# A change to a kernel

A Trainium2 kernel in raw Bass for eight cores. Each change is traced through the code before it is run; then its result is given, and at the end why.

## The inputs

From the reference program:

~~~python
D_MODEL = 1024
BATCH = 4
SEQ = 4096
DEPTH = 1
ATTN_HEADS = 4
ATTN_HEAD_DIM = 64
ATTN_WIDTH = ATTN_HEADS * 2 * ATTN_HEAD_DIM
CONV_WIDTH = D_MODEL // 2
CONV_K = 3
Q_BLOCK = 128
NORM_EPS = 1e-6
LAMBDA_PARAM_STD = 0.1
IN_SPLITS = (
    ATTN_WIDTH,
    ATTN_WIDTH,
    ATTN_WIDTH,
    ATTN_WIDTH,
    CONV_WIDTH,
    CONV_WIDTH,
    CONV_WIDTH,
    CONV_WIDTH,
    D_MODEL,
    D_MODEL,
)
IN_COLS = sum(IN_SPLITS)
kernel_name = "hybrid_diffattn_shortconv_gated_merge"
def setup_inputs(seed: int = 0) -> dict:
    key = jax.random.key(seed)
    ks = jax.random.split(key, 16)
    f32 = jnp.float32
    nrm = lambda k, shape, s: jax.random.normal(k, shape, f32) * s
    return {
        "x": nrm(ks[0], (BATCH, SEQ, D_MODEL), 1.0),
        "w_in": nrm(ks[1], (DEPTH, D_MODEL, IN_COLS), D_MODEL ** -0.5),
        "lambda_q1": nrm(ks[2], (DEPTH, ATTN_HEAD_DIM), LAMBDA_PARAM_STD),
        "lambda_k1": nrm(ks[3], (DEPTH, ATTN_HEAD_DIM), LAMBDA_PARAM_STD),
        "lambda_q2": nrm(ks[4], (DEPTH, ATTN_HEAD_DIM), LAMBDA_PARAM_STD),
        "lambda_k2": nrm(ks[5], (DEPTH, ATTN_HEAD_DIM), LAMBDA_PARAM_STD),
        "subln_gain": 1.0 + nrm(ks[6], (DEPTH, 2 * ATTN_HEAD_DIM), 0.02),
        "conv_w": nrm(ks[7], (DEPTH, CONV_K, CONV_WIDTH), CONV_K ** -0.5),
        "w_attn_o": nrm(ks[8], (DEPTH, ATTN_WIDTH, D_MODEL), ATTN_WIDTH ** -0.5),
        "w_conv_o": nrm(ks[9], (DEPTH, CONV_WIDTH, D_MODEL), CONV_WIDTH ** -0.5),
        "b_merge": nrm(ks[10], (DEPTH, 2 * D_MODEL), 0.01),
        "w_out": nrm(ks[11], (DEPTH, D_MODEL, D_MODEL), D_MODEL ** -0.5),
        "g_pre": 1.0 + nrm(ks[12], (DEPTH, D_MODEL), 0.02),
        "g_post": 1.0 + nrm(ks[13], (DEPTH, D_MODEL), 0.02),
    }
~~~

## The kernel

This version passes the check below. Parts that the changes do not touch are left out, as marked.

~~~python
import contextlib
import math
import ml_dtypes
import numpy as np
import concourse.bass as bass
import concourse.mybir as mybir
from concourse.bass_utils import run_bass_kernel_spmd
F32 = mybir.dt.float32
BF16 = mybir.dt.bfloat16
AF = mybir.ActivationFunctionType
ALU = mybir.AluOpType
D = 1024
KC = 8
NT = 4096
NOWN = 2048
NB = 16
EPS = 1e-6
LAM_INIT = 0.8 - 0.6 * math.exp(-0.3 * 0)
SLOPES = [2.0 ** (-8.0 * (i + 1) / 4) for i in range(4)]
# ... lines 20 to 34 stand in the diff
BACKLOG = 3.5
AHEAD_MAX = 0.5
CONV_LAG = 1
TAP_RANK = 5
# ... lines 39 to 50 stand in the diff
    def diag(dl, place=None):
        return [(4 * s + dl, [(qb, qb if place is None else place) for qb in range(dl, 4)], True)]
# ... lines 53 to 59 left out
GROUPS = [(s, h) for one, two in ((3, 0), (2, 1)) for h in range(4) for s in (one, two)]
S_ORDER = [3, 0, 2, 1]
UNITS = []
# ... lines 63 to 66 left out
NG = len(GROUPS)
PIECES = [(n, kds) for n in range(NU) for kds in PIECE_KDS]
# ... lines 69 to 71 left out
    return sum(len(cols) for _, cols, _ in UNITS[n][3])
def exp_calls(p):
    n, kds = PIECES[p]
    _, s, h, segs, _, _ = UNITS[n]
# ... lines 76 to 91 stand in the diff
    for j, cols, dg in segs:
        for k, (qb, cb) in enumerate(cols):
# ... lines 94 to 100 left out
def width(k):
    return 32 if k == NSTAT - 1 else 128 * len(STAT[k])
def deal_blocks():
    order = {"pe": [], "act": [], "dve": [], "pool": []}
    clock = {"pe": 0.0, "act": 0.0, "dve": 0.0, "pool": 0.0}
    lag = {"pe": 0.3, "act": 0.25, "dve": 0.25, "pool": 0.3}
# ... lines 107 to 122 stand in the diff
        end[item] = clock[eng] + lag[eng]
    def when(*items):
        t = 0.0
        for it in items:
            if it not in end:
                return None
# ... lines 129 to 136 stand in the diff
        def offer(rank, item, cost, *need):
            t = when(*need)
# ... lines 139 to 152 stand in the diff
                    t = when(block_in(n))
                    if t is not None:
# ... lines 155 to 210 stand in the diff
            assert now < 1000.0
            continue
        t, rank, item, cost = min(ready, key=lambda c: c[1])
        did(eng, item, cost)
        kind = item[0]
        if kind == "part":
            step[item[1]] += 1
            if item[2] == 3:
                value = item[1] + 1
        elif kind == "value":
            value += 1
        elif kind == "tile":
            tiles.append(item[1])
        else:
# ... lines 225 to 232 stand in the diff
    for h in range(1, 4):
        out += [("k", 1, 3, h)] + [("k", 0, t, h) for t in range(4)] + [("q", 0, t, h) for t in S_ORDER]
# ... lines 235 to 243 left out
def deal():
    order = {"pe": [], "act": [], "dve": [], "pool": []}
    clock = {"pe": 0.0, "act": 0.0, "dve": 0.0, "pool": 0.0}
    lag = {"pe": 0.22, "act": 0.13, "dve": 0.13, "pool": 0.15}
    end = {}
    def did(eng, item, cost):
        order[eng].append(item)
        clock[eng] += cost
        end[item] = clock[eng] + lag[eng]
# ... lines 253 to 267 left out
    nx = {"qk": 0, "av": 0, "exp": 0, "z": 0, "tr": 0, "mask": 0, "comb": 0, "w": 0, "conv": 0}
# ... lines 269 to 313 left out
    while True:
# ... lines 315 to 317 left out
        eng = min(clock, key=lambda k: (clock[k], k))
        now = clock[eng]
        cands = []
# ... lines 321 to 439 left out
        if eng == "act":
# ... lines 441 to 462 left out
            if not ready:
                times = [c[0] for c in cands]
                clock["act"] = max(now + 0.02, min(times + [now + 0.3]))
                continue
            ready.sort(key=lambda c: c[1])
# ... lines 468 to 474 stand in the diff
            elif item[0] == "copy_a":
                raws.pop(0)
                did("act", item, 0.45)
# ... lines 478 to 481 left out
        if eng == "dve":
            for item in vec:
                kind = item[0]
                rank = 5
# ... lines 486 to 595 left out
        for item in pool_q:
# ... lines 597 to 612 left out
        item, cost = ready[0][1:]
# ... lines 614 to 622 left out
        self.engine = engine
        self.seen = {}
    def wait_ge(self, sem, value):
        if self.seen.get(id(sem), 0) < value:
            self.seen[id(sem)] = value
            self.engine.wait_ge(sem, value)
def build_program():
    nc = bass.Bass("TRN2", target_bir_lowering=False)
    def din(name, shape, dt=F32):
        return nc.dram_tensor(name, list(shape), dt, kind="ExternalInput").ap()
    x_perm = din("x_perm", [NT, D])
# ... lines 634 to 656 left out
    for item in order["pe"]:
        if item[0] in ("av", "avm"):
# ... lines 659 to 669 left out
    with contextlib.ExitStack() as st:
        K = 1024
        ARENA_BYTES = 212736
        arena = st.enter_context(nc.sbuf_tensor("arena", [128, ARENA_BYTES // 2], BF16))
        psum = st.enter_context(nc.psum_tensor("psum", [128, 8, 512], F32))
        def reg(off, nbytes, dt):
            assert off + nbytes <= ARENA_BYTES, (off, nbytes)
            a = arena[:, off // 2:(off + nbytes) // 2]
            return a.bitcast(F32) if dt == F32 else a
        def bank(b):
            return psum[:, b, :]
# ... lines 681 to 683 left out
        def take(n):
            nonlocal o
            r = o
            o += (n + 63) // 64 * 64
            return r
        identb = reg(take(256), 256, BF16)
        mask = reg(take(1024), 1024, BF16).rearrange("p (a q) -> p a q", a=4)
        fsc = reg(take(64), 32, F32)
# ... lines 692 to 694 left out
        small = reg(take(512), 512, F32)
        cw = reg(take(48), 48, F32)
        bm = reg(take(64), 64, F32)
        stats = reg(take(1024), 1024, F32)
# ... lines 699 to 705 stand in the diff
        assert g_off + 4160 <= 9 * K + 512
        assert o <= 9 * K + 512, o
        o = 9 * K + 512
        hTo = reg(take(32 * K), 32 * K, BF16).rearrange("p (a b) -> p a b", a=KC)
        hTh = reg(take(512), 512, BF16).rearrange("p (a b) -> p a b", a=KC)
        v_off = take(33280)
        V = reg(v_off, 33280, BF16).rearrange("p (j h e) -> p j h e", j=32, h=4)
        kt_off = take(32 * K)
        KT = [reg(kt_off + h * 8 * K, 8 * K, BF16) for h in range(4)]
# ... lines 715 to 717 left out
        pt_off = take(12 * K)
# ... lines 719 to 724 left out
        PT = [reg(a, 4 * K, BF16).rearrange("p (a q) -> p a q", a=4) for a in (pt_off, pt_off + 4 * K, pt_off + 8 * K, spare_off)[:NPT]]
        late_ring = [take(2 * K), take(2 * K)]
        r0 = o
        take(20 * K)
        hTp = [reg(take(8 * K), 8 * K, BF16).rearrange("p (a b) -> p a b", a=KC) for _ in range(2)]
# ... lines 730 to 742 stand in the diff
        o = r0
        ring = [reg(a, 2 * K, BF16).rearrange("p (a b) -> p a b", a=KC) for a in [take(2 * K) for _ in range(4)] + late_ring]
# ... lines 745 to 761 left out
        ostage = [reg(a, 4 * K, F32) for a in (wz_off, wz_off + 4 * K, sz_off, spare_off)]
# ... lines 763 to 768 stand in the diff
        S_E2 = small[:, 7:8]
        S_NLAM = small[:, 8:9]
        S_NEGH = small[:, 12:16]
        S_R = [small[:, 16 + 8 * i:24 + 8 * i] for i in range(2)]
        S_L = [small[:, 32 + 8 * i:40 + 8 * i] for i in range(2)]
        S_LL = [small[:, 48 + 8 * i:56 + 8 * i] for i in range(2)]
# ... lines 775 to 786 stand in the diff
        d_wk = [sem(f"wk_landed{h}") for h in range(4)]
# ... lines 788 to 793 left out
        d_xres = [sem(f"xres_landed{b}") for b in range(NOS)]
# ... lines 795 to 807 stand in the diff
        s_normed = sem("columns_normed")
        s_vmm = sem("values_summed")
        s_v = sem("values_stored")
        s_kqmm = sem("keys_summed")
        s_kq = sem("keys_stored")
# ... lines 813 to 854 left out
        def x_source(n):
            kd, i = BLOCKS[n]
# ... lines 857 to 869 stand in the diff
            if what == "k":
                c0 = (kd * 4 + t) * 512
                return KT[h][:, c0:c0 + 512]
            return QT[h][:, t * 512:(t + 1) * 512]
# ... lines 874 to 881 left out
        def partner_keys_used(t):
            return max(k for k, x in enumerate(KQ_EARLY) if x[0] == "k" and x[1:3] == (1, t)) + 1
        def sync_program(engine):
# ... lines 885 to 903 stand in the diff
            engine.dma_start(out=cw, in_=cw_d).then_inc(d_const, 16)
# ... lines 905 to 912 stand in the diff
                if n < NB:
                    if n >= NOS:
                        sp.wait_ge(s_oadd, n - NOS + 1)
                    engine.dma_start(out=xres[n % NOS], in_=x_perm[OUT[n] * 128:(OUT[n] + 1) * 128, :]).then_inc(d_xres[n % NOS], 16)
            sp.wait_ge(s_cgate, 16)
            sp.wait_ge(s_out, NSIDE)
            for n in range(NOS):
                residual(n)
            for n in range(NB - 1):
                sp.wait_ge(s_oadd, n + 1)
                engine.dma_start(out=out_own[OUT[n] * 128:(OUT[n] + 1) * 128, :], in_=ostage[n % NOS]).then_inc(d_out[n % NOS], 16)
                residual(n + NOS)
            sp.wait_ge(s_tail, 4)
            i = OUT[NB - 1]
            engine.dma_start(out=out_own[i * 128:(i + 1) * 128, 0:512], in_=ostage[(NB - 1) % NOS][:, 0:512]).then_inc(d_last[0], 16)
            for b in range(NOS):
                sp.wait_ge(d_out[b], 16 * len(range(b, NB - 1, NOS)))
            sp.wait_ge(d_last[0], 16)
# ... lines 931 to 956 stand in the diff
                kd, i = BLOCKS[n]
# ... lines 958 to 960 left out
                for kc in steps:
                    pe.wait_ge(d_wv[kc // 2], 16)
                    h = hTo[:, kc, i * 128:(i + 1) * 128] if kd == 0 else hTp[(i // 4) % 2][:, kc, (i % 4) * 128:(i % 4 + 1) * 128]
                    mm = engine.matmul(bank(value_bank(n)), lhsT=h, rhs=wv[kc // 2][:, kc % 2, :], start=(kc == 0), stop=(kc == KC - 1))
                if kc == KC - 1:
                    mm.then_inc(s_vmm, 1)
            def kq_step(what, kd, t, h, bk, kc):
                if (what, h) in KQ_RING and (what, kd, t, h) in KQ_LATE:
                    w = ring[KQ_RING[what, h]]
                else:
                    w = wk[h] if what == "k" else wq[h]
                rhs = hTo[:, kc, t * 512:(t + 1) * 512] if kd == 0 else hTp[t % 2][:, kc, :]
# ... lines 973 to 995 stand in the diff
                block_ready(n)
            pe.wait_ge(s_v, 2 * NB)
            pe.wait_ge(s_kq, len(KQ_EARLY))
            def scores(p):
                n, kds = PIECES[p]
                _, s, h, segs, _, _ = UNITS[n]
                for what, kd, t, hh in KQ_LATE:
                    if hh == h and (what == "k" or t == s):
                        pe.wait_ge(s_out, side_at["kq", what, kd, t, hh] + 1)
# ... lines 1005 to 1134 left out
            for n in range(NB):
# ... lines 1136 to 1143 left out
                for half in range(2):
                    for j in range(KC):
                        mm = engine.matmul(bank(b0 + half), lhsT=yT[:, j, i * 128:(i + 1) * 128], rhs=wo[:, j, half * 512:(half + 1) * 512],
                                           start=(j == 0), stop=(j == KC - 1))
                    mm.then_inc(s_omm, 1)
# ... lines 1149 to 1186 stand in the diff
            def exponentials(p):
                n = PIECES[p][0]
# ... lines 1189 to 1197 stand in the diff
                slot = tanh_slot(x)
# ... lines 1199 to 1206 left out
                engine.activation(out=tt[slot], in_=bank(SIDE_BANK[i]), func=AF.Tanh, scale=0.5).then_inc(s_tanh, 1)
# ... lines 1208 to 1230 left out
            for n in range(NB - 1):
                b0 = 2 * (n % 4)
                act.wait_ge(s_omm, 2 * n + 2)
                engine.activation(out=junkf.rearrange("p (a n) -> p a n", a=2), in_=psum[:, b0:b0 + 2, :], func=AF.Square,
                                  accum_out=ssf[:, n:n + 1]).then_inc(s_osq, 1)
# ... lines 1236 to 1239 left out
            for half in range(2):
                act.wait_ge(s_omm, 2 * n + half + 1)
                engine.activation(out=junkf[:, half * 512:half * 512 + 512], in_=bank(b0 + half), func=AF.Square,
                                  accum_out=ssf[:, n + half:n + half + 1]).then_inc(s_osq, 1)
            act.wait_ge(s_tail, 3)
            out_root(n)
            act.wait_ge(s_tail, 5)
            i = OUT[n]
# ... lines 1248 to 1294 stand in the diff
                    store_values(item[1])
                if item == ("store", NBLK - 5):
                    ve.wait_ge(d_const, 112)
                    engine.scalar_tensor_tensor(out=lam_t[:, 0:64], in0=lamt[:, 0:64], scalar=1.0, in1=lamt[:, 64:128],
                                                op0=ALU.mult, op1=ALU.mult, accum_out=S_S1).then_inc(s_lamsum, 1)
                    engine.scalar_tensor_tensor(out=lam_t[:, 64:128], in0=lamt[:, 128:192], scalar=1.0, in1=lamt[:, 192:256],
                                                op0=ALU.mult, op1=ALU.mult, accum_out=S_S2).then_inc(s_lamsum, 1)
                    engine.tensor_scalar(out=gainb, in0=gainb, scalar1=float(0.5 * (1.0 - LAM_INIT)), scalar2=None,
                                         op0=ALU.mult).then_inc(s_scaled, 1)
# ... lines 1304 to 1497 left out
            for half in range(2):
                cols = slice(half * 512, half * 512 + 512)
                engine.scalar_tensor_tensor(out=ostage[b][:, cols], in0=ostage[b][:, cols], scalar=rsf[:, n:n + 1], in1=xres[b][:, cols],
                                            op0=ALU.mult, op1=ALU.add).then_inc(s_tail, 1)
        def gpsimd_program(engine):
            po = Once(engine)
# ... lines 1504 to 1547 stand in the diff
                src = w_y[src[1]] if isinstance(src, tuple) else w_chunk[src]
# ... lines 1549 to 1551 left out
            po.wait_ge(s_vmm, 2 * NB)
# ... lines 1553 to 1657 left out
        hi = bf(f)
        lo = bf(f - hi.astype(np.float32))
        per_r.append((mask, f.reshape(128, 8), np.ascontiguousarray(np.stack([hi, lo], axis=3).reshape(128, 16))))
# ... lines 1661 to 1664 left out
        x_perm = np.ascontiguousarray(np.concatenate([xb[r::2], xb[1 - r::2]], axis=0).reshape(NT, D))
# ... lines 1666 to 1672 left out
        in_maps.append(dict(x_perm=x_perm, x_turn=x_turn, x_halo=x_halo, mask=per_r[r][0], fsc=per_r[r][1], fone=per_r[r][2],
                            **shared))
# ... lines 1675 to 1681 left out
~~~

## The check

Each version is built for the chip and then run in the instruction-level simulator with its race detector on. The run must end, and the outputs must be finite and agree with the reference within bounds. A version can fail by a data race, a semaphore race, a deadlock, NaN or inf, wrong values, a read of memory that it has not written, or a refusal by the build. The simulator fills memory that was never written with NaN and refuses most reads of bytes that still belong to an earlier tile.

## Change 1, to the kernel above

~~~diff
--- before.py
+++ after.py
@@ -20,15 +20,14 @@
 NPT = 4
 NZ = 2
 NR = 6
-NX = 10
+NX = 8
+NTOK = 2
 NOS = 4
 FIRST = 4
-FULL = 4
-SINGLE = 12
+SINGLE = 8
 EARLY_TILES = 30
-X_AT = (4.4, 7.0, 10.0, 14.0, 18.0, 21.0, 24.5, 28.0, 31.5, 35.0)
-WEIGHT_AT = {"v": (9.0, 11.5, 14.0, 16.5), "k": (20.0, 23.0, 26.5, 30.0), "q": (33.5, 37.0)}
-RECIPROCAL = 0.0045
+X_AT = (4.6, 9.0, 12.0, 14.5, 19.5, 23.0, 26.5, 30.0)
+WEIGHT_AT = {"v": (9.0, 13.5, 16.0, 18.0), "k": (21.5, 25.0, 28.5, 32.0), "q": (34.0, 38.0)}
 PIECE_KDS = ((0,), (1,))
 Z_AHEAD = 0
 PACE = 0.05
@@ -39,12 +38,29 @@
 JOIN_LEAD = 0.35
 BLOCKS = []
 for t_ in range(4):
-    BLOCKS += [(0, 4 * t_ + d_) for d_ in range(4)] + [(1, 4 * t_ + d_) for d_ in range(4)]
+    BLOCKS += [(1, 4 * t_ + d_) for d_ in range(4)] + [(0, 4 * t_ + d_) for d_ in range(4)]
 BLOCKS.append((2, 0))
 NBLK = len(BLOCKS)
-STAT = [[n] for n in range(SINGLE)] + [[n, n + 1] for n in range(SINGLE, NBLK - 1, 2)] + [[NBLK - 1]]
+OWN = [n for n in range(NBLK) if BLOCKS[n][0] != 1]
+PARTNER = [n for n in range(NBLK) if BLOCKS[n][0] == 1]
+BY_TOKENS = PARTNER[FIRST:]
+HALVED = [n for n in range(NBLK) if n not in BY_TOKENS]
+STAT = [[n] for n in HALVED if n < SINGLE]
+for n_ in HALVED[len(STAT):-1:2]:
+    STAT.append([n_, n_ + 1])
+STAT.append([NBLK - 1])
 STAT_OF = {n: k for k, blocks in enumerate(STAT) for n in blocks}
 NSTAT = len(STAT)
+RAW = [[n] for n in PARTNER[:FIRST]] + [PARTNER[k:k + 2] for k in range(FIRST, len(PARTNER), 2)]
+RAW_OF = {n: k for k, blocks in enumerate(RAW) for n in blocks}
+LOADS = []
+for n_ in range(NX, NBLK):
+    LOADS += [("x", n_)] + [("tokens", n_)] * (n_ in BY_TOKENS)
+NORM_COUNT, normed_ = {}, 0
+for k_ in range(FIRST, NSTAT):
+    normed_ += KC
+    for n_ in STAT[k_]:
+        NORM_COUNT[n_] = normed_
 def group_units(s):
     def full(j):
         return [(j, [(qb, qb) for qb in range(4)], False)]
@@ -76,16 +92,14 @@
     at = {}
     for j, cols, _ in segs:
         for qb, cb in cols:
-            at[cb] = float(SLOPES[h] * 256.0 * (j - (4 * s + qb if h == 0 else 4 * s + 1.5)))
+            at[cb] = (float(SLOPES[h] * 256.0 * (j - (4 * s + qb if h == 0 else 4 * s + 1.5))), j if kds == (1,) else None)
     runs = []
     for cb in sorted(at):
         if runs and runs[-1][1] == cb and runs[-1][2] == at[cb]:
             runs[-1][1] = cb + 1
         else:
             runs.append([cb, cb + 1, at[cb]])
-    if len(runs) == 1:
-        return [(2 * kd, 2 * kd + 2, *runs[0]) for kd in kds]
-    return [(2 * kds[0], 2 * kds[-1] + 2, *r_) for r_ in runs]
+    return [(2 * kds[0], 2 * kds[-1] + 2, c0, c1, *b) for c0, c1, b in runs]
 def av_list(n, kds, masked):
     _, s, h, segs, first, _ = UNITS[n]
     order = []
@@ -107,16 +121,16 @@
     end = {}
     for n in range(NX):
         end["x", n] = X_AT[n]
-    nx = {"square": 0, "hi": FULL, "root": 0, "lo": FULL, "norm": 0, "store": 0, "sum": 0, "tree": FULL, "copy": 0}
+    nx = {"square": 0, "raw": 0, "token": 0, "troot": 0, "root": 0, "norm": FIRST, "scale": 0, "store": 0, "spread": 0, "tree": 0, "copy": 0}
     step = {n: 0 for n in range(FIRST)}
-    must = [("k", 0, 0, 0)]
+    must = []
     for t in range(4):
-        must += [("k", 0, t, 0)] * (t > 0) + [("q", 0, t, 0)] + [("k", 1, t, h) for h in range(4) if t < 3 or h == 0]
+        must += [("k", 1, t, h) for h in range(4) if t < 3 or h == 0] + [("k", 0, t, 0), ("q", 0, t, 0)]
     more = [x for t in range(4) for x in [("k", 0, t, h) for h in range(1, 4)] + [("q", 0, t, 1)]]
     tiles = []
     value = 0
     def chunk(x):
-        return 2 * x[2] + x[1]
+        return 2 * x[2] + 1 - x[1]
     def did(eng, item, cost):
         order[eng].append(item)
         clock[eng] = round(clock[eng] + cost, 6)
@@ -129,8 +143,18 @@
             t = max(t, end[it])
         return t
     def block_in(n):
-        return ("norm", STAT_OF[n])
-    while nx["norm"] < NSTAT or value < NBLK - 1 or len(tiles) < EARLY_TILES or nx["copy"] < len(tiles) or nx["store"] < NBLK - 1:
+        return ("raw", RAW_OF[n]) if n in RAW_OF else ("norm", STAT_OF[n])
+    free = {("tokens", n): 0.0 for n in BY_TOKENS[:NTOK]}
+    queue = list(LOADS)
+    last = [X_AT[-1]]
+    def freed(item):
+        free[item] = clock[eng] + lag[eng]
+        while queue and queue[0] in free:
+            x = queue.pop(0)
+            last[0] = max(last[0] + 2.0, free[x] + 3.5)
+            end[x] = last[0]
+    while (nx["norm"] < NSTAT or value < NBLK - 1 or len(tiles) < EARLY_TILES or nx["copy"] < len(tiles) or nx["store"] < NBLK - 1
+           or nx["raw"] < len(RAW)):
         eng = min(clock, key=lambda k: (clock[k], k))
         now = clock[eng]
         cands = []
@@ -139,14 +163,11 @@
             if t is not None:
                 cands.append((t, rank, item, cost))
         if eng == "pe":
-            mm = 0.2158 * (2 if now < 13.0 else 1)
-            k = nx["sum"]
+            mm = 0.2158 * (2 if now < 16.0 else 1)
+            k = nx["spread"]
             if k < NSTAT:
-                need = [("root", k - 2)] if k >= 2 else []
-                if k < FULL:
-                    offer(0, ("sum", k), 8 * mm, ("square", k), *need)
-                else:
-                    offer(0, ("sum", k), width(k) / 1200.0 + 0.1, ("lo", k), *need)
+                need = [("root" if k - 2 < FIRST else "norm", k - 2)] if k >= 2 else []
+                offer(0, ("spread", k), 0.6 if k < FIRST else width(k) / 600.0 + 0.1, *[("tree", n) for n in STAT[k]], *need)
             for n in range(FIRST):
                 q = step[n]
                 if q < 4 and all(step[m] > q or (m > n and step[m] >= 0) for m in range(n)):
@@ -155,56 +176,67 @@
                         cands.append((max(t, WEIGHT_AT["v"][q]), 1 + n, ("part", n, q), 2 * mm))
             n = value
             if FIRST <= n < NBLK - 1:
-                offer(10 * STAT_OF[n // 4 * 4] + 8, ("value", n), 8 * mm + 0.05, block_in(n), ("store", n - 2))
+                offer(40 * (n // 4) + 8, ("value", n), 8 * mm + 0.05, block_in(n), ("store", n - 2))
             if value >= FIRST and len(tiles) < EARLY_TILES:
                 for rank, x in [(0, x) for x in must if x not in tiles] + [(1000, x) for x in more if x not in tiles]:
                     c = chunk(x)
                     need = [block_in(n) for n in range(4 * c, 4 * c + 4)]
                     if len(tiles) >= 4:
                         need.append(("copy", len(tiles) - 4))
-                    else:
+                    elif len(tiles) >= 2:
                         need.append(("store", FIRST - 1))
                     left = EARLY_TILES - len(tiles) - sum(1 for y in must if y not in tiles)
                     t = when(*need)
                     if t is not None and (rank == 0 or left > 0):
-                        cands.append((max(t, WEIGHT_AT[x[0]][x[3]]), rank + 10 * STAT_OF[4 * c] + 9, ("tile", x), 8 * mm + 0.05))
+                        cands.append((max(t, WEIGHT_AT[x[0]][x[3]]), rank + 40 * c + 9, ("tile", x), 8 * mm + 0.05))
         elif eng == "act":
-            n = nx["square"]
-            if n < NBLK:
-                need = [("x", n)]
-                if n >= 2:
-                    need.append(("sum", n - 2) if n - 2 < FULL else ("tree", n - 2))
-                offer(2, ("square", n), 1.01 if n < NBLK - 1 else 0.4, *need)
-            k = nx["hi"]
-            if k < NSTAT:
-                offer(1, ("hi", k), 0.11 + width(k) / 1200.0, ("tree", STAT[k][-1]), ("sum", k - 2))
             k = nx["root"]
             if k < NSTAT:
-                offer(0, ("root", k), 0.11 + width(k) / 1200.0, ("sum", k), *([("norm", k - 2)] if k >= 2 else []))
+                offer(0, ("root", k), 0.3 if k < FIRST else 0.21 + width(k) / 1200.0, ("spread", k), *([("norm", k - 2)] if k >= FIRST + 2 else []))
             k = nx["copy"]
             if k < len(tiles):
-                offer(1.5, ("copy", k), 0.54, ("tile", tiles[k]))
+                offer(1, ("copy", k), 0.55, ("tile", tiles[k]))
+            k = nx["raw"]
+            if k < len(RAW):
+                need = [("x", n) for n in RAW[k]]
+                i = BLOCKS[RAW[k][0]][1]
+                if i >= 8:
+                    t2 = i // 4 - 2
+                    need += [("value", n) if n >= FIRST else ("part", n, 3) for n in range(8 * t2, 8 * t2 + 4)]
+                    need += [("tile", x) for x in must if x[0:3] == ("k", 1, t2)]
+                offer(3 + 10 * RAW[k][0], ("raw", k), KC * (0.15 + 128 * len(RAW[k]) / 1200.0), *need)
+            n = nx["square"]
+            if n < len(HALVED):
+                need = [("x", HALVED[n])]
+                if n >= 2:
+                    need.append(("tree", HALVED[n - 2]))
+                offer(2 + 10 * HALVED[n] - 40 * (n >= FIRST), ("square", HALVED[n]), 1.06 if HALVED[n] < NBLK - 1 else 0.4, *need)
+            n = nx["troot"]
+            if n < len(BY_TOKENS):
+                offer(0.5, ("troot", BY_TOKENS[n]), 0.3, ("token", BY_TOKENS[n]))
+            n = nx["token"]
+            if n < len(BY_TOKENS):
+                offer(4 + 10 * BY_TOKENS[n], ("token", BY_TOKENS[n]), 1.06, ("tokens", BY_TOKENS[n]))
         elif eng == "dve":
-            k = nx["lo"]
-            if k < NSTAT:
-                offer(0, ("lo", k), 0.13 + width(k) / 960.0, ("hi", k), ("sum", k - 2))
+            n = nx["scale"]
+            if n < len(PARTNER):
+                m = PARTNER[n]
+                offer(0, ("scale", m), 0.45, ("root", STAT_OF[m]) if m in STAT_OF else ("troot", m))
             n = nx["store"]
             if n < NBLK - 1:
-                offer(1, ("store", n), 0.72, ("part", n, 3) if n < FIRST else ("value", n))
+                need = [("scale", n)] if n in RAW_OF else []
+                offer(1, ("store", n), 0.72, ("part", n, 3) if n < FIRST else ("value", n), *need)
             k = nx["norm"]
             if k < NSTAT:
-                need = [("root", k)]
-                kd, i = BLOCKS[STAT[k][0]]
-                if kd == 1 and i >= 8:
-                    t2 = i // 4 - 2
-                    need += [("value", n) if n >= FIRST else ("part", n, 3) for n in range(8 * t2 + 4, 8 * t2 + 8)]
-                    need += [("tile", x) for x in must if x[0:3] == ("k", 1, t2)]
-                offer(2, ("norm", k), 0.2 + width(k) * RECIPROCAL + KC * (0.062 + width(k) / 960.0), *need)
+                offer(2, ("norm", k), 0.2 + width(k) * 0.0073 + KC * (0.13 + width(k) / 960.0), ("root", k))
         else:
             n = nx["tree"]
-            if n < NBLK:
-                k = STAT_OF[n]
-                offer(0, ("tree", n), 2.6 if n < NBLK - 1 else 1.0, ("square", n), *([("lo", k - 4)] if k >= FULL + 4 else []))
+            if n < len(HALVED):
+                need = [("square", HALVED[n])]
+                k = STAT_OF[HALVED[n]]
+                if k >= 4:
+                    need.append(("spread", k - 4))
+                offer(0, ("tree", HALVED[n]), 2.7 if HALVED[n] < NBLK - 1 else 1.0, *need)
         ready = [c for c in cands if c[0] <= now]
         if not ready:
             clock[eng] = round(max(now + 0.02, min([c[0] for c in cands] + [now + 0.3])), 6)
@@ -225,8 +257,14 @@
             nx[kind] += 1
         if kind == "norm":
             for n in STAT[item[1]]:
-                if n + NX < NBLK:
-                    end["x", n + NX] = max(end["x", n + NX - 1] + 1.9, end[item] + 3.5)
+                freed(("x", n + NX))
+        elif kind == "raw":
+            for n in RAW[item[1]]:
+                freed(("x", n + NX))
+        elif kind == "token":
+            r = nx["token"] - 1 + NTOK
+            if r < len(BY_TOKENS):
+                freed(("tokens", BY_TOKENS[r]))
     return order, tiles
 def late_tiles(early):
     out = []
@@ -468,7 +506,7 @@
             item = ready[0][2]
             if item[0] == "exp":
                 nx["exp"] += 1
-                did("act", item, sum(0.117 + (a1 - a0) * (c1 - c0) * 128 / 1200.0 for a0, a1, c0, c1, _ in exp_calls(item[1])))
+                did("act", item, sum(0.117 + (a1 - a0) * (c1 - c0) * 128 / 1200.0 for a0, a1, c0, c1, _, _ in exp_calls(item[1])))
                 n = PIECES[item[1]][0]
                 if n in MASKED and item[1] == PIECES_OF[n][-1]:
                     vec.append(("mask", n))
@@ -699,7 +737,7 @@
         hpair = reg(take(128), 128, F32).rearrange("p (b n) -> p b n", b=NB)
         hcc = reg(take(128), 128, F32)
         gcol = reg(take(64), 32, F32)
-        onesb = reg(take(256), 256, BF16)
+        take(256)
         g_off = take(4 * K)
         gpost = reg(g_off, 4 * K, F32)
         raw = reg(g_off, 4160, F32).rearrange("p (m q e) -> p m q e", m=2, q=4)
@@ -730,13 +768,12 @@
         wk = [reg(take(2 * K), 2 * K, BF16).rearrange("p (a b) -> p a b", a=KC) for _ in range(4)]
         wq = [reg(take(2 * K), 2 * K, BF16).rearrange("p (a b) -> p a b", a=KC) for _ in range(2)]
         wv = [reg(take(2 * K), 2 * K, BF16).rearrange("p (a b) -> p a b", a=2) for _ in range(4)]
-        xr = reg(pt_off, 40 * K, F32).rearrange("p (n a b) -> p n a b", n=NX, a=KC)
+        xr = reg(pt_off, 32 * K, F32).rearrange("p (n a b) -> p n a b", n=NX, a=KC)
+        xtok = [reg(pt_off + (32 + 4 * i) * K, 4 * K, F32) for i in range(NTOK)]
         assert pt_off + 40 * K <= r0 + 13 * K
         squares = [reg(qt_off + (2 + i) * 4 * K, 4 * K, F32) for i in range(2)]
         sums = [reg(kt_off + a, K, F32) for a in (15 * K, 23 * K, 31 * K, 11 * K)]
         roots = [reg(r0 + (15 + i) * K, K, F32) for i in range(2)]
-        rms = [reg(r0 + (17 + i) * K, K, F32) for i in range(2)]
-        sum_hi, sum_lo = [[reg(take(512), 512, BF16) for _ in range(2)] for _ in range(2)]
         lam_t = reg(r0 + 19 * K + 512, 512, F32)
         onesf = reg(r0 + 19 * K, 512, F32)
         assert o <= ARENA_BYTES, o
@@ -763,6 +800,7 @@
         xres = [reg(side_off + i * 4 * K, 4 * K, F32) for i in range(NOS)]
         junkf = reg(pt_off, 2 * K, BF16)
         S_EPSD = small[:, 0:1]
+        S_EPS64 = small[:, 1:2]
         S_S1 = small[:, 4:5]
         S_S2 = small[:, 5:6]
         S_E1 = small[:, 6:7]
@@ -775,12 +813,17 @@
         S_SS = [small[:, 64 + 4 * i:68 + 4 * i] for i in range(2)]
         S_MS = [small[:, 72 + 4 * i:76 + 4 * i] for i in range(2)]
         S_RS = [small[:, 80 + 4 * i:84 + 4 * i] for i in range(2)]
+        ssp = stats[:, 0:16]
+        sdp = stats[:, 16:32]
+        rk = stats[:, 32:48]
+        fscn = stats[:, 48:112]
         ssf = stats[:, 120:152]
         sdf = stats[:, 152:168]
         rsf = stats[:, 168:184]
         def sem(name):
             return st.enter_context(nc.semaphore("s_" + name))
         d_x = [sem(f"x_landed{b}") for b in range(NX)]
+        d_xtok = [sem(f"tokens_landed{i}") for i in range(NTOK)]
         d_gcol = sem("gain_landed")
         d_fsc = sem("fsc_landed")
         d_wv = [sem(f"wv_landed{q}") for q in range(4)]
@@ -795,13 +838,15 @@
         d_out = [sem(f"out_stored{b}") for b in range(NOS)]
         d_last = [sem(f"last_stored{b}") for b in range(2)]
         s_eps = sem("eps_set")
-        s_onesb = sem("ones_set")
         s_onesf = sem("wide_ones_set")
         s_square = sem("block_squared")
         s_level = sem("square_sums_halved")
         s_sum = sem("square_sums")
-        s_hi = sem("sums_rounded")
-        s_lo = sem("sums_rest")
+        s_raw = sem("columns_gained")
+        s_token = sem("tokens_squared")
+        s_troot = sem("token_roots")
+        s_rk = sem("token_reciprocals")
+        s_scale = sem("token_scales")
         s_sqmm = sem("sums_spread")
         s_root = sem("sums_root")
         s_recip = sem("sums_reciprocal")
@@ -857,13 +902,14 @@
             return x_halo if kd == 2 else x_turn[kd * 16 + i]
         def tokens_of(n):
             return 32 if BLOCKS[n][0] == 2 else 128
-        def normed(n):
-            return KC * (STAT_OF[n] + 1)
-        def wait_sums(queue, n):
-            if n < FULL:
-                queue.wait_ge(s_sqmm, n + 1)
+        def wait_block(queue, n):
+            if n in RAW_OF:
+                queue.wait_ge(s_raw, KC * (RAW_OF[n] + 1))
             else:
-                queue.wait_ge(s_sum, n - FULL + 1)
+                queue.wait_ge(s_normed, NORM_COUNT[n])
+        def value_scale(n):
+            kd, i = BLOCKS[n]
+            return fscn[:, 4 * i:4 * i + 4] if kd == 1 else fsc[:, 0:4]
         def x_landed(n):
             return 16 * (n // NX + 1)
         def kq_dst(what, kd, t, h):
@@ -885,19 +931,32 @@
             sp = Once(engine)
             def x_load(n):
                 if n >= NX:
-                    sp.wait_ge(s_normed, normed(n - NX))
+                    wait_block(sp, n - NX)
+                    if n - NX in HALVED:
+                        sp.wait_ge(s_square, HALVED.index(n - NX) + 1)
                 w = KC * tokens_of(n)
                 engine.dma_start(out=xr[:, n % NX, :, :].rearrange("p a b -> p (a b)")[:, 0:w], in_=x_source(n)).then_inc(d_x[n % NX], 16)
+            def token_load(n):
+                r = BY_TOKENS.index(n)
+                i = BLOCKS[n][1]
+                if r >= NTOK:
+                    sp.wait_ge(s_token, r - NTOK + 1)
+                engine.dma_start(out=xtok[r % NTOK], in_=x_perm[NOWN + i * 128:NOWN + (i + 1) * 128, :]).then_inc(d_xtok[r % NTOK], 16)
             x_load(0)
             engine.dma_start(out=gcol, in_=gpre_d).then_inc(d_gcol, 16)
             engine.dma_start(out=fsc, in_=fsc_d).then_inc(d_fsc, 16)
             x_load(1)
+            sp.wait_ge(d_wv[0], 16)
             x_load(2)
-            sp.wait_ge(d_wv[0], 16)
             x_load(3)
             sp.wait_ge(d_wv[2], 16)
-            for n in range(4, NX):
-                x_load(n)
+            x_load(4)
+            sp.wait_ge(d_wk[0], 16)
+            x_load(5)
+            sp.wait_ge(d_wk[1], 16)
+            x_load(6)
+            sp.wait_ge(d_wk[2], 16)
+            x_load(7)
             engine.dma_start(out=fone, in_=fone_d).then_inc(d_const, 16)
             engine.dma_start(out=mask, in_=mask_d.rearrange("p (a q) -> p a q", a=4)).then_inc(d_const, 16)
             engine.dma_start(out=lamt, in_=lamv.partition_broadcast(128)).then_inc(d_const, 16)
@@ -905,8 +964,11 @@
             engine.dma_start(out=bm, in_=bm_d).then_inc(d_const, 16)
             engine.dma_start(out=gainb, in_=gsub.partition_broadcast(128)).then_inc(d_const, 16)
             engine.dma_start(out=identb, in_=identb_d).then_inc(d_const, 16)
-            for n in range(NX, NBLK):
-                x_load(n)
+            for kind, n in LOADS:
+                if kind == "x":
+                    x_load(n)
+                else:
+                    token_load(n)
             sp.wait_ge(s_comb, 4 * NG)
             engine.dma_start(out=gpost, in_=gpost_d.partition_broadcast(128)).then_inc(d_gpost, 16)
             def residual(n):
@@ -931,26 +993,21 @@
             sp.wait_ge(d_last[1], 16)
         def tensor_program(engine):
             pe = Once(engine)
-            def sums_of_block(n):
-                pe.wait_ge(s_onesf, 1)
-                pe.wait_ge(s_square, n + 1)
-                if n >= 2:
-                    pe.wait_ge(s_root, n - 1)
-                for kc in range(KC):
-                    mm = engine.matmul(bank(n % 2)[:, 0:128], lhsT=onesf, rhs=squares[n % 2][:, kc * 128:(kc + 1) * 128],
-                                       start=(kc == 0), stop=(kc == KC - 1))
-                mm.then_inc(s_sqmm, 1)
             def sums_spread(k):
                 w = sum(tokens_of(n) for n in STAT[k])
-                pe.wait_ge(s_onesb, 1)
-                pe.wait_ge(s_hi, k - FULL + 1)
-                pe.wait_ge(s_lo, k - FULL + 1)
-                if k >= 2:
+                pe.wait_ge(s_onesf, 1)
+                pe.wait_ge(s_sum, HALVED.index(STAT[k][-1]) + 1)
+                if k >= FIRST + 2:
+                    pe.wait_ge(s_normed, KC * (k - 1 - FIRST))
+                elif k >= 2:
                     pe.wait_ge(s_root, k - 1)
-                engine.matmul(bank(k % 2)[:, 0:w], lhsT=onesb, rhs=sum_hi[k % 2][:, 0:w], start=True, stop=False)
-                engine.matmul(bank(k % 2)[:, 0:w], lhsT=onesb, rhs=sum_lo[k % 2][:, 0:w], start=False, stop=True).then_inc(s_sqmm, 1)
+                if k < FIRST:
+                    mm = engine.matmul(bank(k % 2)[:, 0:1], lhsT=sums[k % 4][:, 0:128], rhs=onesf[:, 0:1], start=True, stop=True)
+                else:
+                    mm = engine.matmul(bank(k % 2)[:, 0:w], lhsT=onesf, rhs=sums[k % 4][:, 0:w], start=True, stop=True)
+                mm.then_inc(s_sqmm, 1)
             def block_ready(n):
-                pe.wait_ge(s_normed, normed(n))
+                wait_block(pe, n)
             def value_bank(n):
                 return 2 + n if n < FIRST else 2 + n % 2
             def values(n, steps=range(KC)):
@@ -973,23 +1030,23 @@
                 return engine.matmul(bank(bk), lhsT=w[:, kc, :], rhs=rhs, start=(kc == 0), stop=(kc == KC - 1))
             tile = 0
             for item in BLOCK_ORDER["pe"]:
-                if item[0] == "sum":
-                    (sums_of_block if item[1] < FULL else sums_spread)(item[1])
+                if item[0] == "spread":
+                    sums_spread(item[1])
                 elif item[0] == "part":
                     values(item[1], range(2 * item[2], 2 * item[2] + 2))
                 elif item[0] == "value":
                     values(item[1])
                 else:
                     what, kd, t, h = item[1]
-                    if tile < 4:
+                    if 2 <= tile < 4:
                         pe.wait_ge(s_v, FIRST)
                     if tile >= 4:
                         pe.wait_ge(s_kq, tile - 3)
                     pe.wait_ge((d_wk if what == "k" else d_wq)[h], 16)
-                    for b in range(8 * t + 4 * kd, 8 * t + 4 * kd + 4):
+                    for b in range(8 * t + 4 - 4 * kd, 8 * t + 8 - 4 * kd):
                         block_ready(b)
                     for kc in range(KC):
-                        mm = kq_step(what, kd, t, h, 4 + tile % 4, kc)
+                        mm = kq_step(what, kd, t, h, 4 + (tile + 2) % 4, kc)
                     mm.then_inc(s_kqmm, 1)
                     tile += 1
             for n in range(NBLK):
@@ -1149,38 +1206,61 @@
         def scalar_program(engine):
             act = Once(engine)
             def square(n):
-                if n >= NBLK:
-                    return
                 w = KC * tokens_of(n)
+                r = HALVED.index(n)
                 act.wait_ge(d_x[n % NX], x_landed(n))
-                if n >= 2:
-                    wait_sums(act, n - 2)
-                engine.activation(out=squares[n % 2][:, 0:w], in_=xr[:, n % NX, :, :].rearrange("p a b -> p (a b)")[:, 0:w],
+                if r >= 2:
+                    act.wait_ge(s_sum, r - 1)
+                engine.activation(out=squares[r % 2][:, 0:w], in_=xr[:, n % NX, :, :].rearrange("p a b -> p (a b)")[:, 0:w],
                                   func=AF.Square).then_inc(s_square, 1)
-            def round_sums(k):
-                w = sum(tokens_of(n) for n in STAT[k])
-                wait_sums(act, STAT[k][-1])
-                act.wait_ge(s_sqmm, k - 1)
-                engine.copy(out=sum_hi[k % 2][:, 0:w], in_=sums[k % 4][:, 0:w]).then_inc(s_hi, 1)
+            def gain_columns(k):
+                n0, nb = RAW[k][0], len(RAW[k])
+                i = BLOCKS[n0][1]
+                act.wait_ge(d_gcol, 16)
+                for n in RAW[k]:
+                    act.wait_ge(d_x[n % NX], x_landed(n))
+                if i >= 8:
+                    act.wait_ge(s_kqmm, partner_keys_used(i // 4 - 2))
+                    act.wait_ge(s_vmm, 8 * (i // 4 - 2) + 4)
+                for kc in range(KC):
+                    dst = hTp[(i // 4) % 2][:, kc, (i % 4) * 128:(i % 4 + nb) * 128].rearrange("p (a b) -> p a b", b=128)
+                    engine.activation(out=dst, in_=xr[:, n0 % NX:n0 % NX + nb, kc, :], func=AF.Copy, scale=gcol[:, kc:kc + 1]).then_inc(s_raw, 1)
+            def square_tokens(n):
+                r, i = BY_TOKENS.index(n), BLOCKS[n][1]
+                act.wait_ge(d_xtok[r % NTOK], 16 * (r // NTOK + 1))
+                engine.activation(out=xtok[r % NTOK], in_=xtok[r % NTOK], func=AF.Square, accum_out=ssp[:, i:i + 1]).then_inc(s_token, 1)
+            def token_root(n):
+                r, i = BY_TOKENS.index(n), BLOCKS[n][1]
+                act.wait_ge(s_eps, 3)
+                act.wait_ge(s_token, r + 1)
+                engine.activation(out=sdp[:, i:i + 1], in_=ssp[:, i:i + 1], func=AF.Sqrt, bias=S_EPS64, scale=64.0 / D).then_inc(s_troot, 1)
             def root(k):
                 w = sum(tokens_of(n) for n in STAT[k])
-                act.wait_ge(s_eps, 1)
+                act.wait_ge(s_eps, 3)
                 act.wait_ge(s_sqmm, k + 1)
-                if k >= 2:
-                    act.wait_ge(s_recip, k - 1)
+                if k < FIRST:
+                    i = BLOCKS[STAT[k][0]][1]
+                    engine.activation(out=sdp[:, i:i + 1], in_=bank(k % 2)[:, 0:1], func=AF.Sqrt, bias=S_EPS64, scale=64.0 / D).then_inc(s_root, 1)
+                    return
+                if k >= FIRST + 2:
+                    act.wait_ge(s_recip, k - 1 - FIRST)
                 engine.activation(out=roots[k % 2][:, 0:w], in_=bank(k % 2)[:, 0:w], func=AF.Sqrt, bias=S_EPSD, scale=1.0 / D).then_inc(s_root, 1)
             for item in BLOCK_ORDER["act"]:
                 if item[0] == "square":
                     square(item[1])
-                elif item[0] == "hi":
-                    round_sums(item[1])
+                elif item[0] == "raw":
+                    gain_columns(item[1])
+                elif item[0] == "token":
+                    square_tokens(item[1])
+                elif item[0] == "troot":
+                    token_root(item[1])
                 elif item[0] == "root":
                     root(item[1])
                 else:
                     tile = item[1]
                     what, kd, t, h = KQ_EARLY[tile]
                     act.wait_ge(s_kqmm, tile + 1)
-                    engine.copy(out=kq_dst(what, kd, t, h), in_=bank(4 + tile % 4)).then_inc(s_kq, 1)
+                    engine.copy(out=kq_dst(what, kd, t, h), in_=bank(4 + (tile + 2) % 4)).then_inc(s_kq, 1)
             act.wait_ge(s_lamsum, 2)
             engine.activation(out=S_E1, in_=S_S1, func=AF.Exp).then_inc(s_lamexp, 1)
             engine.activation(out=S_E2, in_=S_S2, func=AF.Exp).then_inc(s_lamexp, 1)
@@ -1189,9 +1269,9 @@
                 act.wait_ge(s_score, p + 1)
                 if n >= NPT:
                     act.wait_ge(s_av, unit_rank[n - NPT])
-                for a0, a1, c0, c1, bias in exp_calls(p):
+                for a0, a1, c0, c1, bias, j in exp_calls(p):
                     ins = engine.activation(out=PT[n % NPT][:, a0:a1, c0 * 128:c1 * 128], in_=psum[:, a0:a1, c0 * 128:c1 * 128],
-                                            func=AF.Exp, bias=bias, scale=0.125)
+                                            func=AF.Exp, bias=bias, scale=0.125 if j is None else rk[:, j:j + 1])
                 ins.then_inc(s_prob, 1)
             def side_tanh(i):
                 x = SIDES[i]
@@ -1248,47 +1328,48 @@
             engine.dma_start(out=out_own[i * 128:(i + 1) * 128, 512:1024], in_=ostage[n % NOS][:, 512:1024]).then_inc(d_last[1], 16)
         def vector_program(engine):
             ve = Once(engine)
-            def rest_of_sums(k):
-                w = sum(tokens_of(n) for n in STAT[k])
-                ve.wait_ge(s_hi, k - FULL + 1)
-                ve.wait_ge(s_sqmm, k - 1)
-                engine.tensor_tensor(out=sum_lo[k % 2][:, 0:w], in0=sums[k % 4][:, 0:w], in1=sum_hi[k % 2][:, 0:w], op=ALU.subtract).then_inc(s_lo, 1)
             def norm(k):
                 w = sum(tokens_of(n) for n in STAT[k])
-                nt, n0 = tokens_of(STAT[k][0]), STAT[k][0]
+                n0 = STAT[k][0]
                 kd, i = BLOCKS[n0]
                 ve.wait_ge(s_root, k + 1)
-                engine.reciprocal(out=rms[k % 2][:, 0:w], in_=roots[k % 2][:, 0:w]).then_inc(s_recip, 1)
-                ve.wait_ge(s_recip, k + 1)
+                rms = bank(k % 2)[:, 256:256 + w]
+                engine.reciprocal(out=rms, in_=roots[k % 2][:, 0:w]).then_inc(s_recip, 1)
+                ve.wait_ge(s_recip, k + 1 - FIRST)
                 ve.wait_ge(d_gcol, 16)
-                if kd == 1 and i >= 8:
-                    ve.wait_ge(s_kqmm, partner_keys_used(i // 4 - 2))
-                    ve.wait_ge(s_vmm, 8 * (i // 4 - 2) + 8)
                 for kc in range(KC):
-                    if kd == 0:
-                        dst = hTo[:, kc, i * 128:i * 128 + w]
-                    elif kd == 1:
-                        dst = hTp[(i // 4) % 2][:, kc, (i % 4) * 128:(i % 4) * 128 + w]
-                    else:
-                        dst = hTh[:, kc, :]
                     if kd == 2:
+                        dst, in1 = hTh[:, kc, :], rms
                         src = xr[:, n0 % NX, :, :].rearrange("p a b -> p (a b)")[:, kc * 32:kc * 32 + 32]
                     else:
+                        dst = hTo[:, kc, i * 128:i * 128 + w].rearrange("p (a b) -> p a b", b=128)
                         src = xr[:, n0 % NX:n0 % NX + len(STAT[k]), kc, :]
-                        dst = dst.rearrange("p (a b) -> p a b", b=128)
-                    in1 = rms[k % 2][:, 0:w] if kd == 2 else rms[k % 2][:, 0:w].rearrange("p (a b) -> p a b", b=128)
+                        in1 = rms.rearrange("p (a b) -> p a b", b=128)
                     engine.scalar_tensor_tensor(out=dst, in0=src, scalar=gcol[:, kc:kc + 1], in1=in1, op0=ALU.mult,
                                                 op1=ALU.mult).then_inc(s_normed, 1)
+            def scale_tokens(n):
+                r, i = PARTNER.index(n), BLOCKS[n][1]
+                if r < FIRST:
+                    ve.wait_ge(s_root, r + 1)
+                else:
+                    ve.wait_ge(s_troot, r - FIRST + 1)
+                engine.reciprocal(out=rk[:, i:i + 1], in_=sdp[:, i:i + 1]).then_inc(s_rk, 1)
+                ve.wait_ge(s_rk, r + 1)
+                ve.wait_ge(d_fsc, 16)
+                engine.tensor_scalar(out=value_scale(n), in0=fsc[:, 4:8], scalar1=rk[:, i:i + 1], scalar2=8.0, op0=ALU.mult,
+                                     op1=ALU.mult).then_inc(s_scale, 1)
             def store_values(n):
                 kd, i = BLOCKS[n]
                 ve.wait_ge(d_fsc, 16)
                 ve.wait_ge(s_vmm, n + 1)
-                fb = fsc[:, kd * 4:kd * 4 + 4].unsqueeze(2).broadcast_to([128, 4, 128])
+                if kd == 1:
+                    ve.wait_ge(s_scale, PARTNER.index(n) + 1)
+                fb = value_scale(n).unsqueeze(2).broadcast_to([128, 4, 128])
                 engine.tensor_tensor(out=V[:, kd * 16 + i, :, 0:128], in0=bank(2 + n if n < FIRST else 2 + n % 2).rearrange("p (h e) -> p h e", h=4), in1=fb,
                                      op=ALU.mult).then_inc(s_v, 1)
             for item in BLOCK_ORDER["dve"]:
-                if item[0] == "lo":
-                    rest_of_sums(item[1])
+                if item[0] == "scale":
+                    scale_tokens(item[1])
                 elif item[0] == "norm":
                     norm(item[1])
                 else:
@@ -1504,44 +1585,48 @@
             engine.memset(S_EPSD, EPS).then_inc(s_eps, 1)
             engine.memset(S_NEGH, -0.5).then_inc(s_eps, 1)
             engine.memset(onesf, 1.0).then_inc(s_onesf, 1)
-            engine.memset(onesb, 1.0).then_inc(s_onesb, 1)
+            engine.memset(S_EPS64, 64.0 * EPS).then_inc(s_eps, 1)
             po.wait_ge(d_x[0], 16)
             for q in range(4):
                 engine.dma_start(out=wv[q], in_=w_wide[0][:, q * 1024:(q + 1) * 1024].rearrange("p (a b) -> p a b", a=2)).then_inc(d_wv[q], 16)
             def halve_squares(n):
                 w = tokens_of(n)
-                sq = squares[n % 2]
+                r = HALVED.index(n)
+                sq = squares[r % 2]
                 k = STAT_OF[n]
                 c0 = 128 * (n - STAT[k][0])
-                n0 = n - FULL
-                po.wait_ge(s_square, n + 1)
+                po.wait_ge(s_square, r + 1)
                 engine.tensor_tensor(out=sq[:, 0:4 * w], in0=sq[:, 0:4 * w], in1=sq[:, 4 * w:8 * w], op=ALU.add).then_inc(s_level, 1)
-                po.wait_ge(s_level, 2 * n0 + 1)
+                po.wait_ge(s_level, 2 * r + 1)
                 engine.tensor_tensor(out=sq[:, 0:2 * w], in0=sq[:, 0:2 * w], in1=sq[:, 2 * w:4 * w], op=ALU.add).then_inc(s_level, 1)
-                po.wait_ge(s_level, 2 * n0 + 2)
-                if k >= FULL + 4:
-                    po.wait_ge(s_lo, k - FULL - 3)
+                po.wait_ge(s_level, 2 * r + 2)
+                if k >= 4:
+                    po.wait_ge(s_sqmm, k - 3)
                 engine.tensor_tensor(out=sums[k % 4][:, c0:c0 + w], in0=sq[:, 0:w], in1=sq[:, w:2 * w], op=ALU.add).then_inc(s_sum, 1)
             def key_weight(h):
                 engine.dma_start(out=wk[h], in_=w_chunk[4 + h].rearrange("p (a b) -> p a b", a=KC)).then_inc(d_wk[h], 16)
             def query_weight(h):
                 engine.dma_start(out=wq[h], in_=w_chunk[h].rearrange("p (a b) -> p a b", a=KC)).then_inc(d_wq[h], 16)
-            key_weight(0)
-            for n in range(FULL, NBLK):
-                if n < FULL + 3:
-                    po.wait_ge(d_x[n], 16)
-                    key_weight(n - FULL + 1)
-                elif n < FULL + 5:
-                    po.wait_ge(d_x[n], 16)
-                    query_weight(n - FULL - 3)
+            for r, n in enumerate(HALVED):
+                if r in (2, 3):
+                    po.wait_ge(d_wv[2 * r - 3], 16)
+                    key_weight(r - 2)
+                elif r in (4, 5):
+                    po.wait_ge(d_wk[r - 4], 16)
+                    key_weight(r - 2)
+                elif r in (6, 7):
+                    po.wait_ge(d_wk[r - 4], 16)
+                    query_weight(r - 6)
                 halve_squares(n)
-                if n == 12:
+                if r == 10:
                     po.wait_ge(d_const, 112)
                     for kd in range(2):
                         engine.tensor_copy(out=V[:, kd * 16:kd * 16 + 16, :, 128:130],
                                            in_=fone[:, kd * 8:kd * 8 + 8].rearrange("p (h e) -> p h e", h=4).unsqueeze(1).broadcast_to(
                                                [128, 16, 4, 2])).then_inc(s_ones, 1)
-            po.wait_ge(s_normed, KC * NSTAT)
+            po.wait_ge(s_raw, KC * len(RAW))
+            po.wait_ge(s_token, len(BY_TOKENS))
+            po.wait_ge(s_normed, KC * (NSTAT - FIRST))
             engine.dma_start(out=wz, in_=w_wide[1].rearrange("p (a b) -> p a b", a=KC)).then_inc(d_wz, 16)
             def weight(w):
                 src = w_order[w]
~~~

### Trace

1. Hunks in order.
- Constants: `NX` 10→8, `NTOK = 2`, `SINGLE = 8`, `FULL` gone, times re-tuned.
- Tables: partner blocks first in each chunk; `HALVED`, `STAT`, `RAW`, `LOADS`, `NORM_COUNT`.
- `exp_calls`: a key block index joins each call.
- `deal_blocks`: new item kinds and needs.
- `deal`: unpacks six fields.
- Memory: `onesb`, `rms`, `sum_hi`, `sum_lo` gone; `xr` 32 KiB, `xtok` 8 KiB.
- Small columns: `S_EPS64`, `ssp`, `sdp`, `rk`, `fscn`; new semaphores.
- SP: gated first loads, token loads.
- PE: one spread matmul per group; tile banks shifted by two.
- ACT: `gain_columns`, `square_tokens`, `token_root`, short `root`, exp scale from `rk`.
- DVE: rms in PSUM, `scale_tokens`, scaled value stores.
- Pool: all halved blocks go through the tree; weight loads re-gated; final waits replaced.

2. Tables by hand. Partner blocks are 0-3, 8-11, 16-19, 24-27; own are 4-7, 12-15, 20-23, 28-31, and 32 is the halo. `BY_TOKENS` has 12 entries. `HALVED` is 0-7, 12-15, 20-23, 28-32, 21 entries. `STAT` is [0]..[7], then `HALVED[8:-1:2]` = 12, 14, 20, 22, 28, 30 as pairs, then [32]: `NSTAT` = 15. Every pair is two consecutive own blocks. `NORM_COUNT` is 8 for block 4, 32 for 7, 40 for 12 and 13, 88 for 32. `RAW` has four singles and six pairs. Pair starts are even, so `n0 % NX + nb` never exceeds 8.

3. Is the mathematics kept? `sdp` = sqrt(64·ss/D + 64·EPS), so `rk` is rstd/8. The exp takes `scale=rk[:, j:j+1]` where the other half takes 0.125: the factor is rstd for that key token, and keys sit on partitions in `psum[:, a0:a1, ...]`. `scale_tokens` gives `fsc[:, 4:8]`·rk·8, the second half of `fsc`, which is what `kd*4` selected. The ones columns of V keep only `fone`, so the denominator takes no rstd, as it should. Partner-half runs are now keyed on (bias, j), so two partner key blocks never share one scale. `j` is the block within a half and `rk` is indexed by the partner's `i`, both 0-15. The product holds.

4. Token sums. For k < 4, `lhsT=sums[k % 4][:, 0:128], rhs=onesf[:, 0:1]` yields one sum per token, on partitions. `sdp[:, i]` has i = k. For later partner blocks, `x_perm` rows 2048+128i are squared with `accum_out=ssp[:, i:i+1]`. `x_perm`'s second half is `xb[1 - r::2]`, the partner. Both paths give [128,1]. `ssp`, `sdp`, `rk`, `fscn` take columns 0-111 of `stats`; `ssf` starts at 120.

5. Squares and tree. `square` index r uses `squares[r%2]` after `s_sum` ≥ r-1, meaning index r-2 is finished. r=2 waits 1, r=20 waits 19. Levels wait 2r+1 and 2r+2, matching two increments per block with the count starting at block 0. `sums[k%4]` waits `s_sqmm` ≥ k-3, which is spread k-4. Each of these Pool-to-Pool reads has its semaphore.

6. Banks 0 and 1 now carry PE writes, ACT reads and DVE's `rms = bank(k % 2)[:, 256:256 + w]`. Could PE enter while DVE reads? Spread k for k ≥ 6 waits `KC * (k - 1 - FIRST)`: k=6 waits 8, exactly norm 4; k=14 waits 72, norms 4-12. Spreads 4 and 5 wait `s_root` 3 and 4, where the earlier bank users are short roots with no DVE access. ACT root k follows spread k, so it follows norm k-2; norm k follows root k. Any two engines on one of these banks are ordered, which the Trainium skill's PSUM page demands per bank and quadrant, even for disjoint columns. The DVE write is fp32, and the multiply takes one tensor from PSUM and one from SBUF, which is legal.

7. `roots[k%2]`: root k ≥ 6 waits `s_recip` ≥ k-5, the reciprocal of k-2. `ve.wait_ge(s_recip, k + 1 - FIRST)` matches a count that starts at k=4.

8. Tile banks. First values use 2-5. Tiles 0 and 1 take 6 and 7 with no wait, 2 and 3 take 4 and 5 after `s_v` ≥ 4, tile 4 returns to 6 after `s_kq` ≥ 1. The ACT copy uses the same formula. Block ranges: kd=1 gives 8t..8t+3, kd=0 gives 8t+4..8t+7, agreeing with `BLOCKS`.

9. X slots. `x_load(8)` waits `s_raw` ≥ 8 and `s_square` ≥ 1, both readers of slot 0. `x_load(12)` waits `NORM_COUNT[4]` = 8, and that norm follows the square through root, spread and sum. `x_load(16)` waits raw group 4, the only reader of block 8. `x_load(32)` waits `RAW_OF[24]` and expects count 16·5, after loads 0, 8, 16, 24, 32. `xtok` r ≥ 2 waits `s_token` ≥ r-1; its landed count is 16·(r//2+1).

10. `hTp` reuse at i=8: `s_vmm` ≥ 4 covers values 0-3; at i=12, ≥ 12 covers 8-11. Partner keys of tiles 0 and 1 are all in `must`, so `partner_keys_used` covers every reader.

11. Can startup deadlock? `x_load(5)` waits `wk[0]`, which Pool issues at r=2 after trees 0 and 1. `x_load(6)` needs `wk[1]`, after tree 2. `x_load(7)` needs `wk[2]`, after tree 3. Trees 0-3 need x 0-3, already issued. `wk[3]` needs tree 4, `wq[0]` tree 5, `wq[1]` tree 6; those need x 4-6 and only spreads up to 2. The model places tiles on `wk[3]` no earlier than 32 and on `wq` from 34, while x4-x6 land at 19.5-26.5 with squares at low rank. No cycle shows.

12. Does the dealt order leave out a real need? Raw, norm, store, scale, troot, spread and tree each list what the code waits for. One gap: `x_load(n)` for partner 0-3 also needs the square, while the model frees at raw. Squares 0-3 depend only on trees 0 and 1 and early x, and x8 lands past 30 in the model, so the gap closes no loop.

13. `sums[3]` at `kt_off + 11K` lies under key tile (0,3,1). `must` has 21 tiles; the nine others go lowest rank first: four of t=0, four of t=1, then (k,0,2,1), which ends at 11K. The other sums lie under (1,3,h), h ≥ 1, never early.

14. Is `rk` ordered before ACT's exp, which never waits `s_rk`? Store 27 waits `s_scale` ≥ 16, each scale waits `s_rk`; PE waits `s_v` ≥ 32 before scores and ACT waits `s_score`. Closed. PT over `xr`: `block_ready` for all 33 blocks precedes scores, including the halo's 88.

15. Pool's `wz` load waits `KC * len(RAW)` = 80, `s_token` ≥ 12, `s_normed` ≥ 88; totals match the increments. `s_eps` reaches 3 in all. `d_const` still reaches 112, issued before any wait on trees past 7. `AF.Copy` with a [128,1] scale is within what an ACTIVATE takes. Space shrinks, and `xr` plus `xtok` fill the same 40 KiB. Left-out lines could still name `FULL`, `onesb` or the old `s_normed` total; nothing printed does.

16. No fault appeared. The riskiest new access is the DVE reciprocal in a bank PE reuses, closed by `pe.wait_ge(s_normed, KC * (k - 1 - FIRST))`; next is ACT's read of `rk`, closed through `s_scale`, `s_v` and `s_score`. The forecast is a pass, with leftover doubt in hidden users of the removed names and in the hidden late-tile tables.

Verdict before the run: it passes the check (chance of passing: 82 in 100).

### Result

The version passed the check.

## Why change 1 passed

A near version deadlocked:

~~~text
DeadlockException: Deadlock detected!
simulate(): machine quiescent with 5 timeline(s) still parked — deadlock:
  Core 0: SP waits for ACT, ACT waits for SP.
  Core 0: SP is stuck at I-84 (EventSemaphore, just before kernel.py:941): s_tokens_squared (Sem150) is 1 and must be >= 2. ACT I-321 (Activation, kernel.py:1227) would add 1, but comes 7 instructions after I-314, where ACT is stuck; 10 more instructions would add to it.
  Core 0: ACT is stuck at I-314 (EventSemaphore, just before kernel.py:1210): s_x_landed4 (Sem104) is 16 and must be >= 32. SP I-88 (DMACopy, kernel.py:935) would add 16, but comes 4 instructions after I-84, where SP is stuck; 2 more instructions would add to it.
[cut]
~~~

From that version to this one (the hunks that bear on the fault; one other is left out):

~~~diff
--- before.py
+++ after.py
@@ -55,4 +54,7 @@
 RAW = [[n] for n in PARTNER[:FIRST]] + [PARTNER[k:k + 2] for k in range(FIRST, len(PARTNER), 2)]
 RAW_OF = {n: k for k, blocks in enumerate(RAW) for n in blocks}
+LOADS = []
+for n_ in range(NX, NBLK):
+    LOADS += [("x", n_)] + [("tokens", n_)] * (n_ in BY_TOKENS)
 NORM_COUNT, normed_ = {}, 0
 for k_ in range(FIRST, NSTAT):
@@ -120,6 +122,4 @@
     for n in range(NX):
         end["x", n] = X_AT[n]
-    for r in range(NTOK):
-        end["tokens", BY_TOKENS[r]] = TOKENS_AT[r]
     nx = {"square": 0, "raw": 0, "token": 0, "troot": 0, "root": 0, "norm": FIRST, "scale": 0, "store": 0, "spread": 0, "tree": 0, "copy": 0}
     step = {n: 0 for n in range(FIRST)}
@@ -145,10 +145,13 @@
     def block_in(n):
         return ("raw", RAW_OF[n]) if n in RAW_OF else ("norm", STAT_OF[n])
-    free, loaded = {}, [NX]
-    def next_x(n):
-        free[n + NX] = clock[eng] + lag[eng] + 3.5
-        while loaded[0] < NBLK and loaded[0] in free:
-            end["x", loaded[0]] = max(end["x", loaded[0] - 1] + 2.0, free[loaded[0]])
-            loaded[0] += 1
+    free = {("tokens", n): 0.0 for n in BY_TOKENS[:NTOK]}
+    queue = list(LOADS)
+    last = [X_AT[-1]]
+    def freed(item):
+        free[item] = clock[eng] + lag[eng]
+        while queue and queue[0] in free:
+            x = queue.pop(0)
+            last[0] = max(last[0] + 2.0, free[x] + 3.5)
+            end[x] = last[0]
     while (nx["norm"] < NSTAT or value < NBLK - 1 or len(tiles) < EARLY_TILES or nx["copy"] < len(tiles) or nx["store"] < NBLK - 1
            or nx["raw"] < len(RAW)):
@@ -255,12 +258,12 @@
         if kind == "norm":
             for n in STAT[item[1]]:
-                next_x(n)
+                freed(("x", n + NX))
         elif kind == "raw":
             for n in RAW[item[1]]:
-                next_x(n)
+                freed(("x", n + NX))
         elif kind == "token":
             r = nx["token"] - 1 + NTOK
             if r < len(BY_TOKENS):
-                end["tokens", BY_TOKENS[r]] = max(end["tokens", BY_TOKENS[r - 1]] + 2.0, end[item] + 3.5)
+                freed(("tokens", BY_TOKENS[r]))
     return order, tiles
 def late_tiles(early):
@@ -962,7 +965,8 @@
             engine.dma_start(out=gainb, in_=gsub.partition_broadcast(128)).then_inc(d_const, 16)
             engine.dma_start(out=identb, in_=identb_d).then_inc(d_const, 16)
-            for n in range(NX, NBLK):
-                x_load(n)
-                if n in BY_TOKENS:
+            for kind, n in LOADS:
+                if kind == "x":
+                    x_load(n)
+                else:
                     token_load(n)
             sp.wait_ge(s_comb, 4 * NG)
~~~

The easiest place to break was the join between SP's single issue order and ACT's dealt order. `token_load(11)` (r = 3) waits `s_token` ≥ 2, and `x_load(12)` stands behind it in the program.

The near version's message shows that cycle. SP is stuck at `s_tokens_squared` 1, needing 2. ACT is stuck at `s_x_landed4` 16, needing 32, which is `square(12)` in slot 12 % 8 = 4. ACT's second token square comes later on ACT. There SP already interleaved the loads, but `next_x` gave `end["x", 12]` from the x chain alone, and tokens had their own times. The model could therefore place `square(12)` ahead of the second `square_tokens`.

In this version `LOADS` drives both sides. `while queue and queue[0] in free:` gives no load an end time until every load before it in SP's list is free. `("tokens", 11)` is freed only by the second token item, so `("x", 12)` has no time before that and `square(12)` must be dealt after it. The remaining token and x waits follow the same way, except the `s_square` waits of `x_load(8)` to `x_load(11)`: the model frees those slots at the raw item alone, the gap that step 12 of the trace names and argues closes no loop.

The deciding rule, that a queue parked on a wait issues nothing behind it, is shown by the message. That the model must follow SP's order comes from the code.

On a chip. No chip run of this version is shown, and a pass in the simulator leaves that open.

The trace in hindsight. The forecast was right. The reasons are incomplete, though: step 12 compared each item's needs with the code's waits but never set SP's load order against the model, and step 9 checked each load's wait alone. The `queue` over `LOADS`, which keeps ACT and SP from blocking each other, was not examined; step 11 covered only the first eight loads. Steps 6 and 14 closed real risks, the reuse of banks 0 and 1 and ACT's read of `rk`. The pass settles, for the simulator, step 15's doubt about left-out users of `FULL` or `onesb`, and the late-tile tables named in step 16.

To carry over. When a schedule is dealt by a model and one queue issues several kinds of loads with waits between them, check that the model releases those loads in that queue's exact program order, not per kind.
